# A change to a kernel

A Trainium2 kernel in raw Bass. Each change is traced through the code before it is run; then its result is given, and at the end why.

## The inputs

From the reference program:

~~~python
D_MODEL = 1024
BATCH = 1
SEQ = 512
DEPTH = 4
N_MIXERS = 3
N_FOX_LAYERS = (DEPTH + 2) // 3
N_GLA_LAYERS = (DEPTH + 1) // 3
N_GDN_LAYERS = DEPTH // 3
RMS_EPS = 1e-6
FOX_HEADS = 8
FOX_HEAD_DIM = D_MODEL // FOX_HEADS
FOX_WIDTH = FOX_HEADS * FOX_HEAD_DIM
FOX_BLOCK = 128
FOX_FGATE_BIAS = 3.0
FOX_IN_DIM = 4 * FOX_WIDTH + FOX_HEADS
GLA_HEADS = 4
GLA_KEY_DIM = D_MODEL // 2 // GLA_HEADS
GLA_VAL_DIM = D_MODEL // GLA_HEADS
GLA_WIDTH = GLA_HEADS * GLA_VAL_DIM
GLA_RANK = 16
GLA_TAU = 16.0
GLA_CHUNK = 64
GLA_IN_DIM = 2 * GLA_HEADS * GLA_KEY_DIM + 2 * GLA_WIDTH + GLA_RANK
GDN_QK_HEADS = 4
GDN_V_HEADS = 8
GDN_HEAD_DIM = D_MODEL // GDN_V_HEADS
GDN_WIDTH = GDN_V_HEADS * GDN_HEAD_DIM
GDN_CONV = 4
GDN_CHUNK = 64
GDN_CONV_DIM = 2 * GDN_QK_HEADS * GDN_HEAD_DIM + GDN_WIDTH
GDN_IN_DIM = GDN_CONV_DIM + GDN_WIDTH + 2 * GDN_V_HEADS
DEPTH_2 = 2
CHUNK = 64
Q_BLOCK = 128
N_MIXERS_2 = 2
ATTN_HEADS = 8
ATTN_HEAD_DIM = 64
ROPE_DIM = ATTN_HEAD_DIM // 4
def setup_inputs(seed=0):
    out = dict(first_inputs(seed))
    for name, value in second_inputs(seed + 1).items():
        if name != "x":
            out[name + "_2"] = value
    return out
def setup_inputs(seed=0):
    import zlib
    import numpy as np
    out = dict(_drawn_inputs(seed))
    spreads = {}
    factors = {'fox_q_gain': 8.0,
     'fox_k_gain': 8.0,
     'gla_o_gain': 3.705,
     'gdn_o_gain': 5.068,
     'attn_lambda_q1_2': 171.264,
     'attn_lambda_q2_2': 8.0,
     'attn_lambda_k2_2': 8.0,
     'attn_subln_g_2': 126.862,
     'attn_lambda_k1_2': 8.0}
    for name, (base, spread) in spreads.items():
        noise = np.random.default_rng([zlib.crc32(name.encode()), seed]).standard_normal(out[name].shape)
        drawn = base * np.exp(spread * noise) if base else spread * noise
        out[name] = jnp.asarray(drawn.astype(out[name].dtype))
    for name, factor in factors.items():
        out[name] = (out[name] * factor).astype(out[name].dtype)
    return out
~~~

## The kernel

This version passes the check below. Parts that the changes do not touch are left out, as marked.

~~~python
from contextlib import ExitStack
import concourse.bass as bass
import numpy as np
from concourse import mybir
F32 = mybir.dt.float32
F32R = mybir.dt.float32r
BF16 = mybir.dt.bfloat16
ALU = mybir.AluOpType
ACT = mybir.ActivationFunctionType
AX = mybir.AxisListType.X
P = 128
SEQ = 512
D = 1024
# ... lines 14 to 22 left out
GDN_QK = 4
GDN_V = 8
ATTN_HEADS = 8
CHUNK = 64
# ... lines 27 to 51 left out
SCORE_BANKS = ((0, 1), (2, 3), (4, 7))
# ... lines 53 to 67 left out
        for tt in range(TT):
# ... lines 69 to 72 left out
def lane(tt, g):
    return 2 * (tt % 2) + g
def rotary_tables():
    half = 8
    inv = np.power(np.float32(500000.0), -np.arange(0, 2 * half, 2, dtype=np.float32) / np.float32(2 * half))
    angle = np.arange(SEQ, dtype=np.float32)[None, :] * inv[:, None].astype(np.float32)
    table = np.zeros((2, P, SEQ), np.float32)
    table[0] = 1.0
    for c in range(0, P, P // 2):
        for m, sign in enumerate((-1.0, 1.0)):
            table[0, c + half * m:c + half * m + half] = np.cos(angle)
            table[1, c + half * m:c + half * m + half] = sign * np.sin(angle)
    return table
# ... lines 86 to 93 stand in the diff
    at = dict(pair=0, full=0, filled=0, act=0, dve=0, gated=0, small=0, loads=0, rms=0, roots=0,
              squares=0, norms=0, added=0, ln=0, mixer={})
    def stage(kind, pairs=0, panels=0, full=0, filled=0, act=0, dve=0, gated=0,
              small=0, loads=0, rms=0, roots=0, squares=0, norms=0, added=0, ln=0, **more):
        st = dict(kind=kind, panels=panels, n_full=full, n_act=act, n_dve=dve, **{k: at[k] for k in at if k != "mixer"})
# ... lines 99 to 101 left out
        before = stages[-1] if stages else None
# ... lines 103 to 108 left out
        earlier = [s["norm"] for s in stages if "norm" in s]
# ... lines 110 to 132 left out
    def project(weights, layer, col, panels, rows, by, to, gated=0, sides=()):
# ... lines 134 to 176 left out
def six_mixer_stack(nc, t, out):
# ... lines 178 to 180 left out
    with ctx:
        base = -(-nc.sbuf_base // 64) * 64
        KB = 1024
        def sb(name, offset_kb, shape, dt=F32):
# ... lines 185 to 191 left out
        buf_a = sb("A", 96, [P, 8, SEQ])
# ... lines 193 to 209 left out
        ident = sb("identity", C0, [P, P])
        ones = sb("ones", C0 + .5, [P, P])
        tri = sb("triangle", C0 + 1, [P, P])
        chunk_tri = sb("chunk_triangle", C0 + 1.5, [P, P])
# ... lines 214 to 222 left out
        cols = sb("columns", C0 + 4.5, [P, 96])
# ... lines 224 to 250 left out
        key_rows = sb("key_rows", 64, [P, TT, GDN_QK * P])
        wq = [sb(f"w_and_queries_{m}", (80, 112)[m], [P, GDN_V, 4, CHUNK]) for m in range(2)]
        k_dec = [heads(f"keys_decayed_{m}", 88 + 4 * m) for m in range(2)]
        qk_dec = [heads(f"scores_decayed_{m}", 120 + 4 * m) for m in range(2)]
        solve_tiles = [[heads(f"{n}_{parity}", at + 4 * m) for m, n in enumerate(
            ("cross_blocks", "inverse_transposed", "solve_1", "solve_2", "solve_3", "solve_4"))]
            for parity, at in enumerate((16, 160))]
        delta_state = heads("delta_state", 184)
# ... lines 259 to 265 stand in the diff
        out_squares = sb("gdn_out_squares", 199.25, [P, P])
        selector = sb("row_selector", 192, [P, 16, P])
        gated_conv = sb("gated_convolution", 198, [P, SEQ])
        q_t = sb("queries", 160, [P, FOX_HEADS, SEQ])
        k_t = sb("keys", 176, [P, FOX_HEADS, SEQ])
# ... lines 271 to 286 left out
        bank = [ctx.enter_context(nc.psum_tensor(f"bank{n}", [P, SEQ], F32)) for n in range(8)]
        def sem(name):
            return ctx.enter_context(nc.semaphore(name))
# ... lines 290 to 317 left out
        small_split = sem("small_weights_split")
        small_full = sem("small_logits_full")
        squares_done = sem("squares_done")
        squares_used = sem("squares_used")
# ... lines 322 to 327 stand in the diff
            "out_taken")}
        diff = {n: sem("attn_" + n) for n in (
            "lam_in", "lam_out", "copied", "rotated", "v_taken", "scores", "max", "exps", "mixed", "turned", "turned_used", "weighed",
            "out_taken", "squares", "sums", "logs", "roots", "normed", "rows", "rows_turned")}
        fox_rsqrt = sem("fox_head_norms_done")
        gla = {n: sem("gla_" + n) for n in (
            "low_rows", "gates", "abs", "log", "sums", "decays", "keys", "keys_turned", "keys_rows",
            "inner_full", "inner", "out_full", "out_taken", "update", "state", "z_taken", "spread")}
        gdn = {n: sem("gdn_" + n) for n in (
            "silu", "rows", "turned", "logits", "logs", "g", "sums", "columns", "exps", "factors", "spread", "qk_ready", "keys_full",
            "keys_rows", "z_taken", "values_full", "values_rows", "selector", "out_squares", "out_means", "out_roots", "out_normed", "out_turned")}
# ... lines 339 to 344 stand in the diff
            for name, steps in (("act", ACT_STEPS), ("dve", DVE_STEPS)):
                if n in steps and name in also:
                    eng.wait_ge(solve[name][lane(tt, g)], len(steps) * (tt // 2) + steps.index(n) + 1)
        def small_columns(name, layer, c0, n):
# ... lines 349 to 393 left out
        def wait_bank(eng, st, j, b):
            if b < 3:
                eng.wait_ge(bank_full, st["full"] + 3 * j + b + 1)
            else:
                eng.wait_ge(w_used[1], st["pair"] + j + 1)
        block = ctx.enter_context(nc.Block())
        @block.sync
        def _(sp):
            for tt in range(TT):
                sp.dma_start(x[:, tt], t["x"][0, tt * P:tt * P + P]).then_inc(x_loaded[tt], 16)
            def load_slot(pair, odd, parts):
                if not (isinstance(pair, int) and pair == 0):
                    sp.wait_ge(w_split, 8 * pair - 4 + 4 * odd)
                for dst, src in parts:
                    sp.dma_start(raw[:, odd][dst], src).then_inc(w_loaded[odd], 16)
# ... lines 409 to 470 left out
        def _(pool):
            pool.memset(ident[:], 0.0).then_inc(pool_step, 1)
# ... lines 473 to 482 left out
            pool.affine_select(out=mask2_b[0:CHUNK], in_=mask2_b[0:CHUNK], compare_op=ALU.is_ge, fill=NEG,
                               base=CHUNK - 1, pattern=[[-1, P]], channel_multiplier=0).then_inc(consts, 1)
# ... lines 485 to 487 left out
            pool.tensor_copy(ident_b[:], ident[:]).then_inc(consts, 1)
            pool.memset(pick[:, 15:16], 1.0).then_inc(consts, 1)
            pool.tensor_copy(chunk_tri[:], tri[:]).then_inc(pool_step, 1)
            pool.wait_ge(pool_step, 6)
            pool.memset(chunk_tri[0:CHUNK, CHUNK:], 0.0).then_inc(consts, 1)
# ... lines 493 to 503 left out
        def _(pe):
# ... lines 505 to 544 left out
            def panel(pair, four, hi, lo, rows, wait_set, begin=dict, between=None, after_ln=False, turned=0):
                halves = 2 if between else 1
# ... lines 547 to 652 left out
            def turn_rows(nth, src, tt, by_pair=False):
                pe.wait_ge(rows_ready, TT * nth + tt + 1)
                for g in range(2):
                    for k in range(4):
                        kt = 4 * g + k
                        dst = bank[2 * tt + g][:, k * P:k * P + P]
                        if by_pair:
                            at = (kt % 2) * 2 * P + (tt % 2) * P
                            dst = bank[4 * (tt // 2) + kt // 2][:, at:at + P]
                        ins = pe.transpose(dst, src[:, tt, kt * P:kt * P + P], ident[:])
                    ins.then_inc(fill_full, 1)
            def small_logits(st, dst):
                pe.wait_ge(small_split, st["small"])
# ... lines 666 to 691 left out
            def spread(st, n, counter, freed, n_rows, dst, norm=0):
                if n >= 4:
                    pe.wait_ge(gated_raw, st["gated"] + freed(n))
                pe.matmul(dst[:], selector[0:n_rows, n], scratch(st, norm)["reciprocals"][0:n_rows], start=True, stop=True).then_inc(counter, 1)
# ... lines 696 to 702 left out
            for st in stages:
# ... lines 704 to 711 left out
                if kind == "join":
# ... lines 713 to 792 left out
                    by_pair = st["norm"] in ("ln1", "ln2") and not st["last"]
# ... lines 794 to 800 left out
                if kind == "fox":
# ... lines 802 to 844 left out
                    def scores(n):
# ... lines 846 to 848 left out
                        dst, keys = bank[2 + n % 3], (i + 1) * P
# ... lines 850 to 903 left out
                if kind == "attn":
                    def head_block(p, pos, odd):
# ... lines 906 to 913 left out
                        dst = bank[pos] if p == 2 else bank[(4, 7)[pos % 2]]
                        piece(st["pair"] + p, HEAD_ORDER[pos], odd, dst, False)
                    def pair_scores(n):
# ... lines 917 to 924 left out
                        keys = (i + 1) * P
# ... lines 926 to 979 left out
                if kind == "gla":
# ... lines 981 to 989 left out
                    pe.wait_ge(gla["keys"], GLA_HEADS)
# ... lines 991 to 1053 left out
                if kind == "gdn":
# ... lines 1055 to 1076 left out
                    def turn_values(n):
# ... lines 1078 to 1080 left out
                        for i in range(4):
                            ins = pe.transpose(bank[4 + g][:, i * P:i * P + P],
                                               buf_b[:, 4 * g + i, tt * P:tt * P + P], ident[:])
# ... lines 1084 to 1088 left out
                    for tt in range(TT):
                        if tt >= 2:
                            pe.wait_ge(gdn["keys_rows"], tt - 1)
                        for h in range(GDN_QK):
                            ins = pe.transpose(bank[6 + tt % 2][:, h * P:h * P + P],
                                               buf_a[:, GDN_QK + h, tt * P:tt * P + P], ident[:])
# ... lines 1095 to 1100 stand in the diff
                        at = slice(tt * P, tt * P + P)
                        for i in range(4):
                            ins = pe.matmul(bank[lane(tt, g)][:, i * P:i * P + P], selector[0:GDN_V, 4 * g + i],
# ... lines 1104 to 1128 stand in the diff
                        if n == 1:
                            pe.wait_ge(solve["prepared"][lane(tt, g)], 5 * (tt // 2) + 3)
                            step(tt, g, n, x1, None, True)
                        if n == 2:
                            after(1)
                            step(tt, g, n, x2, x1)
                        if n == 3:
                            step(tt, g, n, x1, x2)
                        if n == 4:
                            after(2)
                            step(tt, g, n, x3, inverse)
# ... lines 1140 to 1159 left out
                        if n == 12:
                            after(10, 11)
                            step(tt, g, n, x1, x4)
                        if n == 13:
                            step(tt, g, n, inverse, None, True)
                        if n == 14:
                            after(12)
                            step(tt, g, n, x3, x2)
                        if n == 15:
                            after(13, 14)
                            step(tt, g, n, x4, x2)
# ... lines 1171 to 1177 stand in the diff
                        tt, half = c // 2, c % 2
                        solved(pe, g, tt, 16)
                        if c == 0:
                            pe.wait_ge(gdn["selector"], 1)
                        else:
                            pe.wait_ge(recur["state"][g], c)
                        pe.wait_ge(solve["prepared"][lane(tt, g)], 5 * (tt // 2) + 4)
# ... lines 1185 to 1191 left out
                    def write_state(c, g):
                        tt, rows = c // 2, slice(CHUNK * (c % 2), CHUNK * (c % 2) + CHUNK)
                        pe.wait_ge(recur["v_new"][g], c + 1)
                        if c < 2 * TT - 1:
                            for i in range(4):
                                ins = pe.matmul(bank[6 + g][:, i * P:i * P + P], k_dec[tt % 2][rows, 4 * g + i],
                                                v_new[rows, 4 * g + i], start=True, stop=True)
# ... lines 1199 to 1205 stand in the diff
                        if turn == 0:
                            build(tt, g)
                        if turn == 1:
                            products(tt, g)
# ... lines 1210 to 1217 left out
        def _(act):
            steps = [0]
            def link(ins):
                steps[0] += 1
                ins.then_inc(act_step, 1)
                act.wait_ge(act_step, steps[0])
            def load_norm(norm, which, last):
                vectors = [(norm_w, "norm_w")] if norm == "rms" else [(norm_w, norm + "_g_2"), (norm_b, norm + "_b_2")]
                for dst, name in vectors:
                    act.dma_start(dst[:], across(t[name][which])).then_inc(rows_loaded, 16)
# ... lines 1228 to 1232 left out
            def load_vectors(st):
                if st["gated"]:
                    act.wait_ge(gated_low, st["gated"])
                for dst, src in prep_loads(st):
                    with nc.allow_non_contiguous_dma(reason="a few kilobytes of small vectors"):
                        act.dma_start(dst, src).then_inc(mixer_loaded, 16)
            def weights_high(pair, odd):
# ... lines 1240 to 1243 left out
                act.activation(w_hi[:, odd], raw[:, odd], ACT.Copy).then_inc(w_high, 1)
            def high(st, h):
# ... lines 1246 to 1249 left out
                act.activation(g_hi[:, h], gated_tile(st, h)[:], ACT.Copy).then_inc(gated_high, 1)
# ... lines 1251 to 1258 left out
            def square_tiles(st, tiles, base=0, norm=0):
                squares = scratch(st, norm)["squares"]
                for k, src in enumerate(tiles):
# ... lines 1262 to 1266 left out
                    act.activation(o, src, ACT.Square).then_inc(squares_done, 1)
            def behind(st, n):
                if st["to"] == "gate G":
                    high(st, n)
                else:
                    act.wait_ge(dve_freed, st["dve"] + n + 1)
                    dst = buf_a[:, n] if n < 8 else buf_b[:, n - 8]
                    act.activation(dst, dst, ACT.Silu).then_inc(gdn["silu"], 1)
            def side(st, name):
# ... lines 1276 to 1284 left out
                if name == "gdn turned":
                    act.wait_ge(gdn["logits"], 1)
                    link(act.activation(small[:, 1], small[:, 1], ACT.Exp, scale=-1.0))
                    act.activation(small[:, 1], small[:, 1], ACT.Ln, bias=1.0).then_inc(gdn["logs"], 1)
                    act.activation(vec[:, 0:32], vec[:, 0:32], ACT.Exp).then_inc(gdn["logs"], 1)
                    act.activation(small[:, 5], small[:, 5], ACT.Sigmoid).then_inc(gdn["logs"], 1)
                if name == "gdn sums":
                    act.wait_ge(gdn["columns"], 1)
                    act.activation(small[:, 4], small[:, 2], ACT.Exp).then_inc(gdn["exps"], 1)
                    act.activation(small[:, 3], small[:, 3], ACT.Exp).then_inc(gdn["exps"], 1)
# ... lines 1295 to 1297 left out
            for st in stages:
# ... lines 1299 to 1393 left out
                if kind == "project":
                    func, name = (ACT.Silu if "silu" in st["to"] else ACT.Copy), st["to"].split()[-1]
                    dst = {"A": buf_a, "B": buf_b, "C": buf_c, "D": buf_d}.get(name)
# ... lines 1397 to 1412 left out
                if kind == "ffn_up":
                    def up(j, four, first=False):
                        weights_high(st["pair"] + j + 1, 0)
                        for m in range(2):
                            full = (bank_full, st["full"] + 3 * j + m + 1)
                            wait_all(act, full, *([] if first else [(dve_freed, st["dve"] + 2 * j + m - 1)]))
                            act.activation(gate_act[:, m], bank[4 * four + m][:], ACT.Silu).then_inc(act_freed, 1)
                        weights_high(st["pair"] + j + 1, 1)
                        for m in range(2):
# ... lines 1422 to 1424 left out
                            act.activation(o, hidden[:, m], ACT.Copy).then_inc(h_high, 1)
# ... lines 1426 to 1429 left out
                if kind == "fox":
# ... lines 1431 to 1443 left out
                    def exponentials(n):
# ... lines 1445 to 1448 left out
                        keys = (i + 1) * P
# ... lines 1450 to 1460 left out
                    def take_out(h):
                        act.wait_ge(fox["out_full"], 8 * nth + h + 1)
                        act.activation(q_t[:, h], bank[7][:], ACT.Copy).then_inc(fox["out_taken"], 1)
                    def behind_chunk(c, odd):
                        p, b = 4 + c // 4, c % 4
                        if not FOX_ROWS[p] and odd:
                            z = 4 * (p // 7) + b
                            wait_bank(act, st, p, b)
                            act.activation(buf_d[:, z], bank[c % 2][:], ACT.Copy).then_inc(fox["z_taken"], 1)
# ... lines 1470 to 1513 left out
                if kind == "attn":
# ... lines 1515 to 1520 left out
                    def take_head(p, pos):
# ... lines 1522 to 1525 left out
                        src = bank[pos] if p == 2 else bank[(4, 7)[pos % 2]]
                        act.activation(rotary_in[:], src[:], ACT.Copy).then_inc(diff["copied"], 1)
                    def pair_exponentials(n):
                        i = n % TT
                        keys = (i + 1) * P
                        for c in range(2):
# ... lines 1532 to 1535 left out
                            src = bank[SCORE_BANKS[score_slot(n)][c]]
# ... lines 1537 to 1539 left out
                    def take_pair(n):
                        keys = (n % TT + 1) * P
# ... lines 1542 to 1546 left out
                    def take_out(h):
                        act.wait_ge(diff["weighed"], TT * h + TT)
                        act.activation(buf_d[:, h], bank[5][:], ACT.Copy).then_inc(diff["out_taken"], 1)
# ... lines 1550 to 1593 left out
                if kind == "gla":
# ... lines 1595 to 1599 left out
                    for tt in range(TT):
                        act.wait_ge(gla["keys_turned"], tt + 1)
                        if tt == 0:
                            act.wait_ge(gla["keys"], GLA_HEADS)
                        act.activation(k_rows[:, tt], bank[4 + tt % 2][:], ACT.Copy).then_inc(gla["keys_rows"], 1)
# ... lines 1605 to 1631 left out
                if kind == "gdn":
# ... lines 1633 to 1638 left out
                    square_tiles(st, [buf_a[:, n] for n in range(2)])
                    take_gate(2)
                    weights_high(st["pair"] + 1, 0)
                    square_tiles(st, [buf_a[:, n] for n in range(2, 8)], base=2)
                    weights_high(st["pair"] + 1, 1)
                    inverse_root(st, 0, 8)
                    for n in range(3, 7):
                        take_gate(n)
                    take_gate(7)
                    for tt in range(TT):
                        act.wait_ge(gdn["keys_full"], tt + 1)
# ... lines 1650 to 1676 stand in the diff
                        act.wait_ge(recur["out_full"][g], c + 1)
                        act.activation(u_rows[rows, tt, 4 * g:4 * g + 4],
                                       bank[4 + g][OTHER[c % 2]].rearrange("p (a n) -> p a n", n=P), ACT.Copy)\
                            .then_inc(recur["out_free"][g], 1)
# ... lines 1681 to 1692 left out
                    for tt, g, turn in staggered():
# ... lines 1694 to 1701 left out
                        if (tt, g) == (2, 1) and turn in (TURNS, TURNS + 2):
                            for early in range(2):
                                act.wait_ge(solve["full"][lane(2, early)], 2 * n_full)
# ... lines 1705 to 1716 left out
        def _(dve):
            steps = [0]
            def link(ins):
                steps[0] += 1
                ins.then_inc(dve_step, 1)
                dve.wait_ge(dve_step, steps[0])
            def low(st, h):
                dve.wait_ge(gated_high, st["gated"] + h + 1)
                dve.tensor_tensor(g_lo[:, h], gated_tile(st, h)[:], g_hi[:, h].bitcast(F32), ALU.subtract).then_inc(gated_low, 1)
# ... lines 1726 to 1734 left out
            def norm_rows(st, src, n_rows, count, eps, norm=0, base=0, n_squares=16):
                dve.wait_ge(squares_used, st["squares"] + base + n_squares)
                u, y, t = [scratch(st, norm)[n][0:n_rows] for n in ("mean_squares", "reciprocals", "newton")]
                dve.tensor_scalar(u, src[0:n_rows], 1.0 / count, eps, ALU.mult, ALU.add).then_inc(root_in, 1)
# ... lines 1739 to 1749 left out
            def prep(st):
                dve.wait_ge(mixer_loaded, 16 * st["loads"])
                n = {"fox": FOX_HEADS, "gla": GLA_RANK, "gdn": 2 * GDN_V}.get(st["layer_kind"])
                if n:
                    link(dve.memset(s_pair[:].bitcast(F32), 0.0))
                    link(dve.tensor_copy(s_pair[:, :, 0:n], s_raw[:, :, 0:n]))
                    dve.tensor_tensor(s_pair[:, :, 32:32 + n], s_raw[:, :, 0:n], s_pair[:, :, 0:n].bitcast(F32),
                                      ALU.subtract).then_inc(small_split, 1)
# ... lines 1758 to 1772 left out
            def side(st, name, four):
                last = bank[4 * four + 3]
                if name.endswith("logits"):
                    n = {"gla": GLA_RANK, "gdn": 2 * GDN_V}[name.split()[0]]
                    dve.wait_ge(small_full, st["small"])
# ... lines 1778 to 1797 left out
                    dve.tensor_tensor_scan(x_, resets[:], a_, 0.0, ALU.mult, ALU.add).then_inc(gla["sums"], 1)
# ... lines 1799 to 1821 left out
            for st in stages:
                kind, nth = st["kind"], st["nth"]
                if kind in ("fill", "join"):
# ... lines 1825 to 1865 left out
                    def transposed_low(tt):
                        if st["last"]:
                            return
                        for n in (2 * tt, 2 * tt + 1):
# ... lines 1870 to 1872 left out
                            dve.tensor_tensor(xt_lo[at], bank[n][:].rearrange("p (k n) -> p k n", k=4),
                                              xt_hi[at].bitcast(F32), ALU.subtract).then_inc(dve_freed, 1)
                    def add(tt):
                        if kind == "fill":
                            return
                        for j in range(2):
                            if 2 * tt + j < 7:
                                dve.wait_ge(bank_full, st["full"] + 2 * tt + j + 1)
# ... lines 1881 to 1960 left out
                if kind == "project":
                    to = st["to"]
                    for j in range(st["panels"]):
                        if j < len(st.get("sides", ())) and st["sides"][j]:
                            side(st, st["sides"][j], j % 2)
                        for b in range(4 if st.get("by", "dve") == "dve" else 0):
                            wait_bank(dve, st, j, b)
                            src = bank[4 * (j % 2) + b]
                            n = 4 * j + b
                            if to in ("A", "B", "C"):
                                dst = {"A": buf_a, "B": buf_b, "C": buf_c}[to]
                                o = c_rows[:, b, COLS * j:COLS * j + COLS] if st["rows"] else dst[:, n]
                                dve.tensor_copy(o, src[:]).then_inc(dve_freed, 1)
# ... lines 1974 to 1984 left out
                            if to == "gated conv":
# ... lines 1986 to 1988 left out
                                dve.tensor_tensor(buf_a[:, n], buf_a[:, n], src[:], ALU.mult).then_inc(dve_freed, 1)
                                dve.wait_ge(dve_freed, st["dve"] + n + 1)
                                taps(buf_b[:, n], buf_a[:, n], [cols[:, 8 * k + n:8 * k + n + 1] for k in range(3)])
                            if to == "gate G":
# ... lines 1993 to 1995 left out
                                dve.tensor_tensor(gated_conv[:], buf_b[:, n], src[:], ALU.mult).then_inc(dve_freed, 1)
                    if to == "gate G":
                        low(st, KT - 1)
                if kind == "ffn_up":
                    def up(j, four, first=False):
                        for m in range(2):
                            if m == 0:
                                dve.wait_ge(bank_full, st["full"] + 3 * j + 3)
# ... lines 2004 to 2010 left out
                        for m in range(2):
# ... lines 2012 to 2015 left out
                            dve.tensor_tensor(o, hidden[:, m], hi.bitcast(F32), ALU.subtract).then_inc(h_low, 1)
# ... lines 2017 to 2020 left out
                if kind == "fox":
# ... lines 2022 to 2048 left out
                    def forget_sums():
                        logits = bank[7]
                        dve.wait_ge(small_full, st["small"])
# ... lines 2052 to 2066 left out
                        dve.tensor_tensor(cum_split[32:32 + FOX_HEADS], cum_rows[0:FOX_HEADS],
                                          cum_split[0:FOX_HEADS].bitcast(F32), ALU.subtract).then_inc(fox["cum_split"], 1)
# ... lines 2069 to 2119 left out
                if kind == "attn":
# ... lines 2121 to 2125 left out
                    def pair_max(n):
                        for c in range(2):
# ... lines 2128 to 2133 left out
                            src = bank[SCORE_BANKS[score_slot(n)][c]]
# ... lines 2135 to 2145 left out
                    def rotate(p, pos):
                        c, h = 4 * (p - 2) + pos, 2 * (p - 2) + pos // 2
                        dst, scale = (buf_b[:, h], 1.0) if pos % 2 else (buf_a[:, h], 64 ** -.5)
# ... lines 2149 to 2153 left out
                        dve.tensor_tensor(dst, dst, rotary_sin[:], ALU.add).then_inc(diff["rotated"], 1)
# ... lines 2155 to 2197 left out
                    for h in range(ATTN_HEADS):
# ... lines 2199 to 2201 left out
                        dve.scalar_tensor_tensor(g_lo[:, h], bank[6 + h % 2][:], cols[:, 1:2], g_hi[:, h].bitcast(F32),
                                                 ALU.mult, ALU.subtract).then_inc(gated_low, 1)
                if kind == "gla":
                    dve.wait_ge(w_used[1], st["pair"])
                    for h in range(GLA_HEADS):
# ... lines 2207 to 2212 left out
                        dve.tensor_tensor(o, k, d_[:, :, CHUNK - 1:CHUNK].to_broadcast([P, 8, CHUNK]), ALU.mult)\
                            .then_inc(gla["keys"], 1)
                    def mask(tt):
# ... lines 2216 to 2220 left out
                    for c in range(7):
# ... lines 2222 to 2226 left out
                        for g in range(2):
                            dve.wait_ge(gla["update"], 2 * c + g + 1)
                            for h in (2 * g, 2 * g + 1):
                                o = slice(h * 256, h * 256 + 256)
                                src = bank[6 + g][:, (h % 2) * 256:(h % 2) * 256 + 256]
# ... lines 2232 to 2256 left out
                if kind == "gdn":
                    def wide(ap, n=P):
                        return ap.unsqueeze(2).to_broadcast([P, ap.shape[1], n])
                    def four_of(b):
                        return bank[b][:].rearrange("p (a n) -> p a n", n=P)
# ... lines 2262 to 2265 left out
                    for n in range(8):
                        dve.wait_ge(gdn["spread"], n + 1)
                        dve.scalar_tensor_tensor(buf_a[:, n], buf_a[:, n], float(P) ** -.5 if n < GDN_QK else 1.0,
                                                 bank[4 + n % 2][:], ALU.mult, ALU.mult).then_inc(gdn["qk_ready"], 1)
                    for n in range(2 * TT):
                        tt, g = divmod(n, 2)
                        dve.wait_ge(gdn["values_full"], n + 1)
                        dve.tensor_tensor(u_rows[:, tt, 4 * g:4 * g + 4], four_of(4 + g),
                                          wide(small[:, 5, tt * GDN_V + 4 * g:tt * GDN_V + 4 * g + 4]), ALU.mult)\
                            .then_inc(gdn["values_rows"], 1)
                    dve.wait_ge(gdn["keys_rows"], TT)
# ... lines 2277 to 2310 stand in the diff
                                .then_inc(solve["prepared"][lane(tt, g)], 1)
                        if turn == 4:
                            keys = key_rows[:, tt, 2 * g * P:(2 * g + 2) * P].rearrange("p (a n) -> p a n", n=P)
                            link(dve.tensor_tensor(by_pair(k_dec[m][:, four]), paired(keys),
                                                   by_pair(wide(small[:, 3, at])), ALU.mult))
                            dve.wait_ge(solve["decays"][lane(tt, g)], 3 * u + 2)
                            link(dve.tensor_copy(chunk_decay[:, tt, four], x3[:, four, CHUNK - 1::CHUNK]))
# ... lines 2318 to 2334 stand in the diff
                            o = other = inverse[:, four]
                        if n == 17:
                            ins = dve.tensor_copy(u_rows[:, tt, four], src)
                        else:
                            ins = dve.tensor_tensor(o, other, src, ALU.add)
                        ins.then_inc(solve["dve"][lane(tt, g)], 1)
                        if n == 14:
                            at = slice(tt * GDN_V + 4 * g, tt * GDN_V + 4 * g + 4)
                            keys = key_rows[:, tt, 2 * g * P:(2 * g + 2) * P].rearrange("p (a n) -> p a n", n=P)
                            dve.tensor_tensor(by_pair(x3[:, four]), paired(keys), by_pair(wide(small[:, 4, at])), ALU.mult)\
                                .then_inc(solve["prepared"][lane(tt, g)], 1)
                    def new_values(c, g):
# ... lines 2347 to 2350 left out
                        dve.tensor_tensor(v_new[rows, four], u_rows[rows, tt, four], four_of(4 + g)[rows], ALU.subtract)\
                            .then_inc(recur["v_new"][g], 1)
# ... lines 2353 to 2369 left out
                    def out_normalise(tt, h0, n):
                        o, at = u_rows[:, tt, h0:h0 + n], tt * GDN_V + h0
                        dve.tensor_tensor(o, o, wide(out_norms[:, 1, at:at + n]), ALU.mult).then_inc(gdn["out_normed"], 1)
# ... lines 2373 to 2440 left out
~~~

## The check

Each version is built for the chip and then run in the instruction-level simulator with its race detector on. The run must end, and the outputs must be finite and agree with the reference within bounds. A version can fail by a data race, a semaphore race, a deadlock, NaN or inf, wrong values, a read of memory that it has not written, or a refusal by the build. The simulator fills memory that was never written with NaN and refuses most reads of bytes that still belong to an earlier tile. The race detector takes semaphore waits and drains, with what follows from them, as order. Queue order serves between TensorE's matmuls and transposes, except in the row-tile case below; on another engine it does not order a compute instruction's write after an earlier compute instruction's read, whatever the distance. It also counts as data races, when nothing orders them, two engines on one PSUM bank and 32-partition quadrant, reads included; two matmuls from different row tiles of one tiling mode into one bank and quadrant; and two Pool instructions in which different Q7 cores both read or both write the same 16 partitions, the cores being counted from each operand's start partition. A wait on an engine's compute instruction covers its earlier compute instructions. Most reads of SBUF or PSUM bytes last written under another tensor's name are refused, padding included.

## Change 1, to the kernel above

~~~diff
--- before.py
+++ after.py
@@ -86,8 +86,9 @@
 def block_masks():
     row, col = np.arange(P)[:, None], np.arange(P)[None, :]
     same = row // CHUNK == col // CHUNK
-    block = row // 16 == col // 16
-    return np.stack([block & (col < row), same & ~block & (col < row), same]).astype(np.float32)
+    r, c = row % CHUNK, np.arange(CHUNK)[None, :]
+    block = r // 16 == c // 16
+    return np.stack([np.hstack([block & (c < r), r <= c]), np.hstack([~block & (c < r), r == c]), same]).astype(np.float32)
 PREP_LOADS = {"fox": 4, "gla": 4, "gdn": 9, "attn": 7, "conv": 3}
 def plan(layers):
     stages = []
@@ -259,7 +260,9 @@
         v_new = heads("values_new", 188)
         u_rows = buf_c[:].rearrange("p (t c) (a n) -> p t (c a) n", t=TT, n=P)
         masks = sb("block_masks", 196, [P, 3, P])
-        in_block, across_blocks, same_chunk = masks[:, 0], masks[:, 1], masks[:, 2]
+        in_block, across_blocks, same_chunk = masks[:, 0, 0:CHUNK], masks[:, 1, 0:CHUNK], masks[:, 2]
+        own_tri, own_identity = masks[:, 0, CHUNK:], masks[:, 1, CHUNK:]
+        halves = [slice(CHUNK * c, CHUNK * c + CHUNK) for c in range(2)]
         small = sb("gate_columns", 197.5, [P, 8, 32])
         chunk_decay = sb("chunk_decay", 198.5, [P, TT, GDN_V, 2])
         out_norms = sb("gdn_out_norms", 198.75, [P, 4, 32])
@@ -322,6 +325,7 @@
         root_in = sem("root_wanted")
         root_out = sem("root_done")
         rows_r = sem("norm_rows_done")
+        first_quadrants = sem("gdn_first_quadrants_done")
         fox = {n: sem("fox_" + n) for n in (
             "consts", "logits", "log", "cum_rows", "cum_split", "squares", "sums", "rows", "rows_turned", "q_taken", "k_taken",
             "v_taken", "z_taken", "silu", "scores", "exps", "normed", "max", "turned", "turned_used", "out_full",
@@ -339,6 +343,10 @@
         solve = {n: [sem(f"gdn_{n}_{q}") for q in range(4)] for n in (
             "full", "prepared", "decays", "act", "dve")}
         n_full = 2 + LAST_STEP
+        def own_chunk(parity):
+            return [v[:, :, 0:CHUNK] for v in solve_tiles[parity]]
+        def four_own(q):
+            return bank[q][:, 0:4 * CHUNK].rearrange("p (a n) -> p a n", n=CHUNK)
         recur = {n: [sem(f"gdn_{n}_{g}") for g in range(2)] for n in (
             "ws", "v_new", "update", "state", "out_full", "out_free")}
         def solved(eng, g, tt, n, also=("act", "dve")):
@@ -1095,6 +1103,7 @@
                         ins.then_inc(gdn["keys_full"], 1)
                         turn_values(4 + tt)
                     pe.wait_ge(gdn["factors"], 1)
+                    crossings = [0]
                     def build(tt, g):
                         if tt >= 2:
                             solved(pe, g, tt - 2, LAST_STEP)
@@ -1104,25 +1113,42 @@
                                             cum_rows[0:GDN_V, at], start=True, stop=True)
                         ins.then_inc(solve["full"][lane(tt, g)], 1)
                     def products(tt, g):
-                        at = slice(tt * P, tt * P + P)
                         pe.wait_ge(solve["decays"][lane(tt, g)], 3 * (tt // 2) + 2)
-                        for i in range(2):
-                            k = buf_a[:, GDN_QK + 2 * g + i, at]
-                            pe.matmul(bank[lane(tt, g)][:, i * P:i * P + P], k, k, start=True, stop=True)
-                        for i in range(2):
-                            ins = pe.matmul(bank[lane(tt, g)][:, (2 + i) * P:(3 + i) * P], buf_a[:, GDN_QK + 2 * g + i, at],
-                                            buf_a[:, 2 * g + i, at], start=True, stop=True)
+                        for m in range(2):
+                            for i in range(2):
+                                for c in range(2):
+                                    at = slice(tt * P + CHUNK * c, tt * P + CHUNK * c + CHUNK)
+                                    right = buf_a[:, (0 if m else GDN_QK) + 2 * g + i, at]
+                                    ins = pe.matmul(bank[lane(tt, g)][halves[c], (2 * m + i) * CHUNK:(2 * m + i + 1) * CHUNK],
+                                                    buf_a[:, GDN_QK + 2 * g + i, at], right, start=True, stop=True)
                         ins.then_inc(solve["full"][lane(tt, g)], 1)
                     def step(tt, g, n, left, right, flip=False):
                         if n > 1:
                             solved(pe, g, tt, n - 1)
                         for i in range(4):
-                            h, o = 4 * g + i, bank[lane(tt, g)][:, i * P:i * P + P]
-                            ins = pe.transpose(o, left[:, h], ident[:]) if flip else \
-                                pe.matmul(o, left[:, h], right[:, h], start=True, stop=True)
+                            for c, rows in enumerate(halves):
+                                h, o = 4 * g + i, four_own(lane(tt, g))[rows, i]
+                                if n == 17:
+                                    o = bank[lane(tt, g)][rows, i * P:i * P + P]
+                                ins = pe.matmul(o, left[rows, h], own_identity[rows] if flip else right[rows, h],
+                                                start=True, stop=True)
+                        ins.then_inc(solve["full"][lane(tt, g)], 1)
+                    def keys_step(tt, g, keys, solved_by):
+                        solved(pe, g, tt, 15)
+                        for crossed in range(2):
+                            if crossed:
+                                crossings[0] += 1
+                                ins.then_inc(first_quadrants, 1)
+                                pe.wait_ge(first_quadrants, crossings[0])
+                            for i in range(4):
+                                for c, rows in enumerate(halves):
+                                    d = halves[1 - c if crossed else c]
+                                    at = i * P + CHUNK * c
+                                    ins = pe.matmul(bank[lane(tt, g)][d, at:at + CHUNK], keys[rows, 4 * g + i, d],
+                                                    solved_by[rows, 4 * g + i], start=True, stop=True)
                         ins.then_inc(solve["full"][lane(tt, g)], 1)
                     def solve_step(tt, g, n):
-                        cross, inverse, x1, x2, x3, x4 = solve_tiles[tt % 2]
+                        cross, inverse, x1, x2, x3, x4 = own_chunk(tt % 2)
                         def after(*earlier):
                             for e in earlier:
                                 solved(pe, g, tt, e)
@@ -1171,7 +1197,7 @@
                         if n == 16:
                             after(15)
                             pe.wait_ge(solve["prepared"][lane(tt, g)], 5 * (tt // 2) + 5)
-                            step(tt, g, n, x3, x1)
+                            keys_step(tt, g, solve_tiles[tt % 2][4], x1)
                         if n == 17:
                             step(tt, g, n, x1, u_rows[:, tt])
                     def read_state(c, g):
@@ -1199,7 +1225,7 @@
                             ins.then_inc(recur["update"][g], 1)
                         for i in range(4):
                             ins = pe.matmul(bank[4 + g][OTHER[c % 2], i * P:i * P + P],
-                                            qk_dec[tt % 2][rows, 4 * g + i, rows], v_new[rows, 4 * g + i], start=False,
+                                            qk_dec[tt % 2][rows, 4 * g + i, 0:CHUNK], v_new[rows, 4 * g + i], start=False,
                                             stop=i == 3, skip_group_check=True)
                         ins.then_inc(recur["out_full"][g], 1)
                     for tt, g, turn in staggered():
@@ -1650,27 +1676,28 @@
                         act.activation(key_rows[:, tt], bank[6 + tt % 2][:], ACT.Copy).then_inc(gdn["keys_rows"], 1)
                     def decays(tt, g):
                         s, four, u = solve["decays"][lane(tt, g)], slice(4 * g, 4 * g + 4), tt // 2
-                        cross, inverse, x1, x2, x3, x4 = solve_tiles[tt % 2]
+                        cross, inverse, x1, x2, _, x4 = own_chunk(tt % 2)
+                        x3 = solve_tiles[tt % 2][4]
                         act.wait_ge(solve["prepared"][lane(tt, g)], 5 * u + 1)
                         act.activation(x2[:, four], x2[:, four], ACT.Exp, scale=-1.0).then_inc(s, 1)
                         act.activation(x3[:, four], bank[lane(tt, g)][:].rearrange("p (a n) -> p a n", n=P), ACT.Exp)\
                             .then_inc(s, 1)
                         act.wait_ge(solve["prepared"][lane(tt, g)], 5 * u + 2)
-                        o = qk_dec[tt % 2][:, four]
+                        o = qk_dec[tt % 2][:, four, 0:CHUNK]
                         act.activation(o, o, ACT.Exp).then_inc(s, 1)
                     def take_step(tt, g, n):
                         four = slice(4 * g, 4 * g + 4)
                         act.wait_ge(solve["full"][lane(tt, g)], n_full * (tt // 2) + 2 + n)
                         if n == 2:
                             act.wait_ge(solve["prepared"][lane(tt, g)], 5 * (tt // 2) + 4)
-                        cross, inverse, x1, x2, x3, x4 = solve_tiles[tt % 2]
+                        cross, inverse, x1, x2, x3, x4 = own_chunk(tt % 2)
                         dst = {1: x2, 2: x3, 3: x4, 5: x1, 6: x2, 8: x3, 10: x4, 11: x1, 12: x3, 13: x4, 15: x1}
                         if n == 16:
                             act.activation(wq[tt % 2][:, four, 0::3],
                                            bank[lane(tt, g)][:].rearrange("p (a c n) -> p a c n", c=2, n=CHUNK), ACT.Copy)\
                                 .then_inc(solve["act"][lane(tt, g)], 1)
                         else:
-                            act.activation(dst[n][:, four], bank[lane(tt, g)][:].rearrange("p (a n) -> p a n", n=P), ACT.Copy)\
+                            act.activation(dst[n][:, four], four_own(lane(tt, g)), ACT.Copy)\
                                 .then_inc(solve["act"][lane(tt, g)], 1)
                     def take_out(c, g):
                         tt, rows = c // 2, slice(CHUNK * (c % 2), CHUNK * (c % 2) + CHUNK)
@@ -2277,34 +2304,37 @@
                     dve.tensor_copy(small[:, 7], small[:, 4]).then_inc(gdn["factors"], 1)
                     dve.wait_ge(gdn["values_rows"], 2 * TT)
                     def paired(ap):
-                        return ap.unsqueeze(2).to_broadcast([P, 2, 2, P])
+                        return ap.unsqueeze(2).to_broadcast([P, 2, 2, ap.shape[2]])
                     def by_pair(ap):
                         return ap.rearrange("p (a b) n -> p a b n", b=2)
                     def masked(mask):
-                        return mask.unsqueeze(1).to_broadcast([P, 4, P])
+                        return mask.unsqueeze(1).to_broadcast([P, 4, CHUNK])
                     def build(tt, g, turn):
                         four, at = slice(4 * g, 4 * g + 4), slice(tt * GDN_V + 4 * g, tt * GDN_V + 4 * g + 4)
-                        kq, m = bank[lane(tt, g)][:].rearrange("p (c a n) -> p c a n", c=2, n=P), tt % 2
-                        cross, inverse, x1, x2, x3, x4 = solve_tiles[m]
+                        kq, m = bank[lane(tt, g)][:, 0:4 * CHUNK].rearrange("p (c a n) -> p c a n", c=2, n=CHUNK), tt % 2
+                        cross, inverse, x1, x2, _, x4 = own_chunk(m)
+                        x3, decayed_qk = solve_tiles[m][4], qk_dec[m][:, four, 0:CHUNK]
                         u = tt // 2
                         if turn == 0:
                             dve.wait_ge(solve["full"][lane(tt, g)], n_full * (tt // 2) + 1)
                             if tt >= 2:
                                 dve.wait_ge(recur["out_full"][g], 2 * (tt - 1))
-                            link(dve.tensor_tensor(x1[:, four], four_of(lane(tt, g)), wide(small[:, 2, at]), ALU.subtract))
+                            for c, rows in enumerate(halves):
+                                ins = dve.tensor_tensor(x1[rows, four], four_of(lane(tt, g))[rows, :, halves[c]],
+                                                        wide(small[:, 2, at], CHUNK)[rows], ALU.subtract)
+                            link(ins)
                             dve.tensor_scalar(x2[:, four], x1[:, four], 0.0, None, ALU.max)\
                                 .then_inc(solve["prepared"][lane(tt, g)], 1)
-                            dve.tensor_scalar(qk_dec[m][:, four], x1[:, four], 0.0, None, ALU.min)\
+                            dve.tensor_scalar(decayed_qk, x1[:, four], 0.0, None, ALU.min)\
                                 .then_inc(solve["prepared"][lane(tt, g)], 1)
                         if turn == 2:
                             dve.wait_ge(solve["full"][lane(tt, g)], n_full * u + 2)
                             dve.wait_ge(solve["decays"][lane(tt, g)], 3 * u + 1)
                             link(dve.tensor_tensor(by_pair(x2[:, four]), by_pair(x2[:, four]), paired(kq[:, 0]), ALU.mult))
-                            link(dve.tensor_tensor(x2[:, four], x2[:, four], wide(small[:, 6, at]), ALU.mult))
+                            link(dve.tensor_tensor(x2[:, four], x2[:, four], wide(small[:, 6, at], CHUNK), ALU.mult))
                         if turn == 3:
                             dve.wait_ge(solve["decays"][lane(tt, g)], 3 * u + 3)
-                            link(dve.tensor_tensor(by_pair(qk_dec[m][:, four]), by_pair(qk_dec[m][:, four]),
-                                                   paired(kq[:, 1]), ALU.mult))
+                            link(dve.tensor_tensor(by_pair(decayed_qk), by_pair(decayed_qk), paired(kq[:, 1]), ALU.mult))
                             link(dve.tensor_tensor(cross[:, four], x2[:, four], masked(across_blocks), ALU.mult))
                             dve.wait_ge(solve["prepared"][lane(tt, g)], 5 * u + 2)
                             dve.tensor_tensor(x1[:, four], x2[:, four], masked(in_block), ALU.mult)\
@@ -2318,17 +2348,18 @@
                             link(dve.tensor_tensor(by_pair(wq[m][:, four, 1:3].rearrange("p a c n -> p a (c n)")),
                                                    paired(buf_a[:, 2 * g:2 * g + 2, tt * P:tt * P + P]),
                                                    by_pair(x3[:, four]), ALU.mult))
-                            dve.tensor_tensor(qk_dec[m][:, four], qk_dec[m][:, four], masked(chunk_tri[:]), ALU.mult)\
+                            dve.tensor_tensor(decayed_qk, decayed_qk, masked(own_tri), ALU.mult)\
                                 .then_inc(solve["prepared"][lane(tt, g)], 1)
                     def take_step(tt, g, n):
                         four = slice(4 * g, 4 * g + 4)
-                        src = four_of(lane(tt, g))
-                        cross, inverse, x1, x2, x3, x4 = solve_tiles[tt % 2]
+                        src = four_of(lane(tt, g)) if n == 17 else four_own(lane(tt, g))
+                        cross, inverse, x1, x2, _, x4 = own_chunk(tt % 2)
+                        x3 = solve_tiles[tt % 2][4]
                         dve.wait_ge(solve["full"][lane(tt, g)], n_full * (tt // 2) + 2 + n)
                         if n in ACT_STEPS:
                             solved(dve, g, tt, n, ("act",))
                         if n in (1, 11):
-                            o, other = (inverse if n == 1 else x2)[:, four], masked(ident[:])
+                            o, other = (inverse if n == 1 else x2)[:, four], masked(own_identity)
                         elif n == 14:
                             o = other = x2[:, four]
                         else:
~~~

### Trace

1. Hunks in order.
 - `block_masks`: three [128,128] planes; planes 0 and 1 become two 64-column halves.
 - `masks` views: `in_block`, `across_blocks`, `own_tri`, `own_identity` (64 wide each), and `halves` = 0:64, 64:128.
 - New semaphore `first_quadrants`.
 - `own_chunk` (columns 0:64 of the solve tiles) and `four_own` (columns 0:256 of a bank).
 - PE `products`: eight matmuls with M=64, N=64.
 - PE `step`: eight matmuls with K=64; flips go through `own_identity`.
 - PE `keys_step` for step 16, in two passes.
 - The output matmul reads `qk_dec[..., 0:CHUNK]`.
 - ACT `decays` and `take_step`, DVE `build` and `take_step`: 64-wide views, with `x3` full width in some places.

2. Mask values. Old row 70, column 66 is global: same chunk, same 16-block, col < row. New: r=6, c=2, `block & (c < r)` is true. Row 100, column 66: r=36, c=2, `~block & (c < r)` is true. `own_tri` is `r <= c`. The old `chunk_tri` is a copy of `tri` with `[0:CHUNK, CHUNK:]` zeroed, which fits an upper triangle. `own_identity` has row 64 equal to column 0. Each hstack gives [128,128], so the stack and its 1.5 KB at 196 keep their shape.

3. Does PE read `own_identity` before it is loaded? DVE `prep` waits `mixer_loaded` for all loads of the stage. Step 1 waits `prepared >= 5*(tt//2)+3`, raised by the DVE `in_block` product, which follows that wait. The load is ordered by transitivity. `selector` at 192 spans 8 KB nominally and covers 196, but GDN uses slots 0 to 7, ending at 196. Whatever raises `gdn["selector"]` is awaited at c=0. The writers of the selector's upper slots are left out.

4. DVE turn 0. The bank holds cum[column] for 128 columns. For c=1, `x1[64:128, four]` takes columns 64:128 minus `small[:, 2]` broadcast to 64, then sliced to those rows. Partitions match on all three operands. Is the first half left unlinked? `link(ins)` waits on the second instruction, and a wait covers earlier ones on that engine. `x2` takes the max, and `decayed_qk` the min, over 64 columns. The previous `x1` reader is PE step 17 of tt-2; PE's build waits `solved(..., LAST_STEP)`, and DVE waits for build's `full`. That reuse is ordered.

5. `products`. It waits `decays >= 3u+2`, so the ACT exponential of the bank is finished, and `prepared` was awaited by ACT before that. For m=0, i=1, c=1: stationary is keys 64:128 of the tile, output partitions 64:128, columns 64:128. For m=1, i=0: columns 128:192, key by query. DVE reads `bank[:, 0:256]` as (c=2, a=2, n=64), so `kq[:, 0]` is keys and `kq[:, 1]` queries. Each matmul has K=128, hence one row tile. `paired` now takes `ap.shape[2]`, giving 64 here and 128 for `key_rows`; both agree with the `by_pair` partner.

6. `step`. Row tile c reads partitions 64c to 64c+63 and writes the same partition range of the bank. Do two row tiles meet in one quadrant? Row tile 0 touches quadrants 0 and 1, row tile 64 touches 2 and 3. Each step with n > 1 first waits for consumers of n-1, so successive steps are ordered too. Step 1 waits for `prepared` 3, raised after turn 3 has read `kq[:, 1]`. The flip gives out[m,n] = left[n,m], in own-chunk columns. Each start flag clears only bits; the Trainium skill's PSUM page says the data stay, and no group here accumulates over several matmuls. Eight matmuls still end in one `full` increment, keeping `n_full` = 2 + 17.

7. `keys_step`, first trip (tt=0, g=0). Pass 0: row tile 0 writes partitions 0:64, columns i*128 to +64; row tile 64 writes 64:128, columns i*128+64 to +128. Pass 1 swaps partitions while keeping columns: row tile 0 now writes 64:128. That would meet row tile 64's earlier write, and queue order does not serve across row tiles of one tiling mode. `ins.then_inc(first_quadrants, 1)` sits on the last matmul of pass 0, and `pe.wait_ge(first_quadrants, 1)` precedes pass 1. The wait covers all eight. A middle call uses the next count, and the eighth (tt=3, g=1) waits 8. The depth constants give one GDN layer, so restarting `crossings` does not arise. All 128x512 values are written exactly once.

8. Is step 16's product right? The old result is the sum over k of x3[k,m] x1[k,n], with x1 nonzero only where k and n share a chunk. New columns i*128+64c use only rows of chunk c, with m over both halves. ACT reads `(a c n)` into `wq[..., 0::3]`, unchanged and consistent. The full `solve_tiles[..][4]` is x3 (cross, inverse, solve_1, solve_2, solve_3), written 128 wide by DVE at n == 14 before `prepared` 5, which PE awaits.

9. `x3` reuse. ACT writes all 128 columns in `decays`; DVE turn 4 reads them for `chunk_decay` and `wq`, then raises `prepared` 4. ACT at n == 2 waits that before writing the narrow x3. At n == 14 DVE waits `full` of 14, so PE's read of narrow x3 is finished. No unwritten column is read: the upper columns of the other solve tiles have no printed reader left.

10. Step 17 uses K=64 halves of x1 and `u_rows[:, tt]`, N=128, output at i*P; DVE selects `four_of` for n == 17. It waits for step 16's ACT read, so the crossed row tiles are complete. The next build on that bank waits `LAST_STEP`.

11. `qk_dec`. min, exp, product and `own_tri` all use columns 0:64. The output matmul takes `[rows, h, 0:CHUNK]` for both chunks, M=64 as before. The `out_full` wait at turn 0 still guards reuse.

12. Legality. `panel` assigns its own `halves`, local to that function. All K=64 operand pairs start on partition 0 or 64 together; outputs start at 0 or 64, as the Trainium skill's TensorE page asks of tile positions. All of them are F32, and each output fits one bank. One more semaphore beside the printed families stays under the 256 on the core, of which some are reserved, as far as the printed names show. The middle solve steps are left out, but they call `step` with chunk-diagonal tiles.

13. Weighing. The riskiest new access is pass 1 of `keys_step`, a different row tile writing quadrants just written; `pe.wait_ge(first_quadrants, crossings[0])` closes it. The second is PE's late read of `masks`, ordered by `prepared` at the start, with only unseen selector writes left as doubt. No fault follows from the printed lines, so the forecast is a pass.

Verdict before the run: it passes the check (chance of passing: 84 in 100).

### Result

The version passed the check. It also gave the right result on a Trainium2 chip.

## Why change 1 passed

A near version failed with a data race:

~~~text
PsumBankConflict: PSUM bank conflict (core 0): PE WRITE(bank0) and the earlier PE WRITE(bank0) both use PSUM bank 0, partitions 0-31, and nothing orders them: the earlier instruction is PE instruction #3303 and engine PE is only synchronized with PE instructions through #3282. PSUM collision: two Tensor Engine matmuls from different row tiles (stationary operands at SBUF partitions 0 and 64, tiling mode 64x128) write the same PSUM bank quadrant (partitions 0-127 and 0-127) without ordering. The PE array runs different row tiles of one tiling mode concurrently; on trn2 this is NRT error 1004 (PSUM_COLLISION) at 4 or more fp32 columns per matmul and silently wrong sums at 1-2 columns.
[cut]
~~~

From that version to this one (the hunks that bear on the fault; 3 others are left out):

~~~diff
--- before.py
+++ after.py
@@ -1127,10 +1129,22 @@
                             for c, rows in enumerate(halves):
                                 h, o = 4 * g + i, four_own(lane(tt, g))[rows, i]
-                                if n == 16:
-                                    o = bank[lane(tt, g)][:, i * P + CHUNK * c:i * P + CHUNK * c + CHUNK]
                                 if n == 17:
                                     o = bank[lane(tt, g)][rows, i * P:i * P + P]
                                 ins = pe.matmul(o, left[rows, h], own_identity[rows] if flip else right[rows, h],
                                                 start=True, stop=True)
+                        ins.then_inc(solve["full"][lane(tt, g)], 1)
+                    def keys_step(tt, g, keys, solved_by):
+                        solved(pe, g, tt, 15)
+                        for crossed in range(2):
+                            if crossed:
+                                crossings[0] += 1
+                                ins.then_inc(first_quadrants, 1)
+                                pe.wait_ge(first_quadrants, crossings[0])
+                            for i in range(4):
+                                for c, rows in enumerate(halves):
+                                    d = halves[1 - c if crossed else c]
+                                    at = i * P + CHUNK * c
+                                    ins = pe.matmul(bank[lane(tt, g)][d, at:at + CHUNK], keys[rows, 4 * g + i, d],
+                                                    solved_by[rows, 4 * g + i], start=True, stop=True)
                         ins.then_inc(solve["full"][lane(tt, g)], 1)
                     def solve_step(tt, g, n):
~~~

The weak point is step 16. Its left operand is 128 columns wide, so each K=64 half of the contraction must reach all 128 output partitions of `bank[lane(tt, g)]`. The halves start at SBUF partitions 0 and 64, which makes them two row tiles.

In the near version `step` gave both of them `bank[lane(tt, g)][:, i * P + CHUNK * c:i * P + CHUNK * c + CHUNK]`. Both wrote partitions 0-127 of one bank, in disjoint columns, back to back. The message names that: stationary operands at partitions 0 and 64, tiling mode 64x128, bank 0, nothing ordering them.

`keys_step` splits the output by `d`. In the first pass tile 0 writes partitions 0-63 and tile 64 writes 64-127. The second pass swaps them. Between the passes, `ins.then_inc(first_quadrants, 1)` and `pe.wait_ge(first_quadrants, crossings[0])` order the swap. Within a pass no quadrant is shared.

The deciding rule, in both the message and the Trainium skill's PSUM page, is that different row tiles of one tiling mode may not write one bank and quadrant unordered. The other steps write only `[rows, ...]`, and `solved(pe, g, tt, n - 1)` stands between successive steps.

The trace in hindsight. The forecast was right, and step 7 decided it: it found the crossing of row tiles in `keys_step` and the wait that orders it. Step 6 closed the same risk for the ordinary steps. No statement is shown false by the printed lines. Step 3 says "`selector` at 192 spans 8 KB nominally and covers 196, but GDN uses slots 0 to 7, ending at 196". 16 slots of 512 bytes do give 8 KB and slot 7 does end at 196. The printed lines support the limit: PE's `build` reads slot `4 * g + i`, at most 7, and the DVE waits for eight counts of `gdn["spread"]`. The GDN matmuls that raise `gdn["spread"]` are left out, so the limit is not fully shown. The simulator pass settles the doubt about mask bytes there, and the middle solve steps that step 12 left open. The chip result was also right.

To carry over. When a matmul's contraction is split into K=64 halves at partitions 0 and 64, check for each half which PSUM bank and quadrants its output covers; where both halves reach one quadrant of one bank, even in different columns, look for a semaphore wait or an explicit drain between them.
